# A change to a kernel

A Trainium2 kernel in Tile. Each change is traced through the code before it is run; then its result is given, and at the end why.

## The inputs

From the reference program:

~~~python
D_MODEL = 1024
BATCH = 1
SEQ = 2048
DEPTH = 1
MIX_WIDTH = D_MODEL
ATTN_WIDTH = MIX_WIDTH // 2
SGU_WIDTH = MIX_WIDTH - ATTN_WIDTH
HEAD_DIM = 64
N_Q_HEADS = ATTN_WIDTH // HEAD_DIM
N_KV_HEADS = 2
Q_PER_KV = N_Q_HEADS // N_KV_HEADS
KV_WIDTH = N_KV_HEADS * HEAD_DIM
WINDOW = 128
BLOCK = 128
ROPE_THETA = 500000.0
ROT_DIM = HEAD_DIM // 4
SGU_CHUNK = 128
N_SGU_GROUPS = 4
SGU_GROUP_DIM = SGU_WIDTH // N_SGU_GROUPS
D_FF = -(-8 * D_MODEL // (3 * 256)) * 256
IN_WIDTH = ATTN_WIDTH + 2 * KV_WIDTH + 2 * SGU_WIDTH
LN_EPS = 1e-5
ALPHA = (2.0 * DEPTH) ** 0.25
BETA = (8.0 * DEPTH) ** -0.25
kernel_name = "hybrid_swa_sink_gmlp_deepnorm_block"
_drawn_inputs = setup_inputs
def setup_inputs(seed: int = 0) -> dict:
    key = jax.random.key(seed)
    ks = jax.random.split(key, 24)
    f32 = jnp.float32
    L = DEPTH
    def nrm(k, shape, scale):
        return jax.random.normal(k, shape, f32) * scale
    x = jax.random.normal(ks[0], (BATCH, SEQ, D_MODEL), f32)
    positions = jnp.broadcast_to(jnp.arange(SEQ, dtype=jnp.int32)[None, :], (BATCH, SEQ))
    col_scale = jnp.concatenate([
        jnp.ones((ATTN_WIDTH + KV_WIDTH,), f32),
        jnp.full((KV_WIDTH,), BETA, f32),
        jnp.full((2 * SGU_WIDTH,), BETA, f32)])
    w_in = nrm(ks[1], (L, D_MODEL, IN_WIDTH), D_MODEL ** -0.5) * col_scale
    return {
        "x": x,
        "positions": positions,
        "ln_in_g": 1.0 + nrm(ks[2], (D_MODEL,), 0.02),
        "ln_in_b": nrm(ks[3], (D_MODEL,), 0.02),
        "w_in": w_in,
        "b_in": nrm(ks[4], (L, IN_WIDTH), 0.02),
        "attn_sinks": nrm(ks[5], (L, N_Q_HEADS), 0.5),
        "sgu_ln_g": 1.0 + nrm(ks[6], (L, SGU_WIDTH), 0.02),
        "sgu_ln_b": nrm(ks[7], (L, SGU_WIDTH), 0.02),
        "sgu_w": nrm(ks[8], (L, N_SGU_GROUPS, SGU_CHUNK, SGU_CHUNK), 0.5 * SGU_CHUNK ** -0.5),
        "sgu_b": 1.0 + nrm(ks[9], (L, N_SGU_GROUPS, SGU_CHUNK), 0.1),
        "w_out": nrm(ks[10], (L, MIX_WIDTH, D_MODEL), BETA * MIX_WIDTH ** -0.5),
        "b_out": nrm(ks[11], (L, D_MODEL), 0.02),
        "ln_mix_g": 1.0 + nrm(ks[12], (L, D_MODEL), 0.02),
        "ln_mix_b": nrm(ks[13], (L, D_MODEL), 0.02),
        "w_gate": nrm(ks[14], (L, D_MODEL, D_FF), BETA * D_MODEL ** -0.5),
        "w_up": nrm(ks[15], (L, D_MODEL, D_FF), BETA * D_MODEL ** -0.5),
        "w_down": nrm(ks[16], (L, D_FF, D_MODEL), BETA * D_FF ** -0.5),
        "ln_ffn_g": 1.0 + nrm(ks[17], (L, D_MODEL), 0.02),
        "ln_ffn_b": nrm(ks[18], (L, D_MODEL), 0.02),
    }
def setup_inputs(seed=0):
    import zlib
    import numpy as np
    out = dict(_drawn_inputs(seed))
    spreads = {}
    factors = {'ln_in_g': 2.76,
     'ln_in_b': 2.896,
     'b_in': 6.45,
     'attn_sinks': 64.0,
     'sgu_ln_g': 64.0,
     'sgu_ln_b': 64.0,
     'sgu_b': 4.612,
     'b_out': 11.341,
     'ln_mix_g': 7.935,
     'ln_mix_b': 7.599,
     'ln_ffn_g': 8.228,
     'ln_ffn_b': 8.338}
    for name, (base, spread) in spreads.items():
        noise = np.random.default_rng([zlib.crc32(name.encode()), seed]).standard_normal(out[name].shape)
        drawn = base * np.exp(spread * noise) if base else spread * noise
        out[name] = __import__('jax').numpy.asarray(drawn.astype(out[name].dtype))
    for name, factor in factors.items():
        out[name] = (out[name] * factor).astype(out[name].dtype)
    return out
~~~

## The kernel

This version passes the check below. Parts that the changes do not touch are left out, as marked.

~~~python
from contextlib import ExitStack
import concourse.bass as bass
import concourse.tile as tile
from concourse import mybir
from concourse.masks import make_identity
from concourse._compat import with_exitstack
F32 = mybir.dt.float32
F32R = mybir.dt.float32r
I32 = mybir.dt.int32
U32 = mybir.dt.uint32
AF = mybir.ActivationFunctionType
ALU = mybir.AluOpType
PSUM = bass.MemoryType.PSUM
MAN = {mybir.EngineType.Pool}
DRAM = bass.MemoryType.DRAM
P = 128
S = 2048
D = 1024
NT = S // P
KT = D // P
NQ = 8
NKV = 2
G = NQ // NKV
HD = 64
ROT = 16
HALF = ROT // 2
ATTN = 512
QKV = 768
SGW = 512
NH = SGW // P
DFF = 2816
NF = DFF // P
ALPHA = 2.0 ** 0.25
EPS = 1e-5
NEG = -1e30
SCALE = HD ** -0.5
HTOK = S // 2
HTT = HTOK // P
THETA = 500000.0
GROUPS = ((0, 6), (6, 8), (14, 8))
PI_SAFE = 3.1415925
HALF_PI = 1.5707963267948966
INV_2PI = 0.15915494309189535
MAGIC = 12582912.0
def f32b(ap):
    return ap.bitcast(F32)
def two_pi_parts():
    import math
    from fractions import Fraction
    rest = Fraction("6.283185307179586476925286766559005768394")
    parts = []
    for _ in range(3):
        m, e = math.frexp(float(rest))
        q = Fraction(math.floor(m * 2 ** 11)) * Fraction(2) ** (e - 11)
        parts.append(float(q))
        rest -= q
    return parts + [float(rest)]
@with_exitstack
def hybrid_block(ctx, tc, x, pos, ln_col, ln_in_g, ln_in_b, wqkv, wsu, wsv, b_qkv, b_su, b_sv, sinks,
                 sgu_g, sgu_b, wsT, bs, w_out, b_out, mix_col, mix_g, mix_b, w_gate, w_up, w_down,
                 ffn_g, ffn_b, out):
    nc = tc.nc
    V, A, PL, PE, SP = nc.vector, nc.scalar, nc.gpsimd, nc.tensor, nc.sync
    def pool(stack, name, bufs, **kw):
        return stack.enter_context(tc.tile_pool(name=name, bufs=bufs, reuse_waits="tile", **kw))
    dram = pool(ctx, "dram", 1, space=DRAM)
    mixd = [[dram.tile([P, NH, P], F32, name=f"mix_{i}_{j}") for j in range(2)] for i in range(NT)]
    hTd = [dram.tile([P, 2, KT, 2, P], F32, name=f"hTd_{i}") for i in range(NT // 2)]
    t2d = dram.tile([P, 4, 512], F32, name="t2d")
    hd = [dram.tile([P, D], F32, name=f"hd_{i}") for i in range(NT)]
    vd_ = [dram.tile([P, SGW], F32, name=f"vd_{i}") for i in range(NT)]
    zd = [dram.tile([P, D], F32, name=f"zd_{i}") for i in range(NT)]
    h2d = [dram.tile([P, D], F32, name=f"h2d_{i}") for i in range(NT)]
    h2T = [dram.tile([P, KT, 512], F32, name=f"h2T_{i}") for i in range(NT // 4)]
    aD = [[dram.tile([P, n, HTOK], F32, name=f"aD_{f}_{h}") for h in range(2)] for f, n in GROUPS]
    tD = {nm: dram.tile([P, 4, n, 512], F32, name=f"tD_{nm}")
          for nm, n in [("h0", 4)] + [(f"d{g}", GROUPS[g][1] // 2) for g in range(len(GROUPS))]}
    accd = [[dram.tile([P, D], F32, name=f"accd_{g}_{i}") for i in range(NT)]
# ... lines 79 to 81 left out
    small = pool(ctx, "small", 3)
    front = ExitStack()
    pst = ExitStack()
    bc = {q: pool(ctx, "bc_" + q, 1, side="right") for q in ("b22", "t3")}
    rawp = pool(front, "rawp", 4, side="right")
    bsvp = pool(front, "bsvp", 1, side="right")
    bsv = bsvp.tile([P, SGW], F32, name="bsv")
    wsp = bsvp.tile([P, NH, 2, P], F32R, name="wsp")
    ident = base.tile([P, P], F32, name="ident")
    make_identity(nc, ident)
    nhalf = base.tile([P, 1], F32, name="nhalf")
    V.memset(nhalf, -0.5)
    gcol = base.tile([P, NH], F32, name="gcol")
    bcol = base.tile([P, NH], F32, name="bcol")
    sucol = base.tile([P, NH], F32, name="sucol")
    mcol = base.tile([P, 2, KT], F32, name="mcol")
    lncol = base.tile([P, 2, KT], F32, name="lncol")
    xrs = base.tile([P, NT], F32, name="xrs")
    xnm = base.tile([P, NT], F32, name="xnm")
    def raw(name):
        return rawp.tile([P, D], F32, tag="raw", name=name)
    def bcast(row_ap, name, p=None, tag="cst"):
        t = (p or cst).tile([P, D], F32, tag=tag, name=name)
        SP.dma_start(t, row_ap.partition_broadcast(P))
        return t
    def moments(src, n=D, rs=None):
        c = n // 512
        st = small.tile([P, 2, 6], F32, tag="st", name="st")
        mv = small.tile([P, 2], F32, tag="mv", name="mv")
        ve = small.tile([P, 1], F32, tag="ve", name="ve")
        if rs is None:
            rs = small.tile([P, 1], F32, tag="rs", name="rs")
        for j in range(c):
            V.bn_stats(st[:, j, :], src[:, j * 512:(j + 1) * 512])
        V.bn_aggr(mv, st[:, :c, :])
        V.tensor_scalar(ve, mv[:, 1:2], EPS, None, ALU.add)
        PL.tensor_tensor(rs, ve, nhalf, ALU.pow)
        return mv[:, 0:1], rs
    def normalize(dst, src, n=D):
        mu, rs = moments(src, n)
        V.tensor_scalar(dst, src, mu, rs, ALU.subtract, ALU.mult)
    def x_moments(src, i):
        mu, rs = moments(src, rs=xrs[:, i:i + 1])
        V.tensor_scalar(xnm[:, i:i + 1], mu, rs, -1.0, ALU.mult, ALU.mult)
    def x_normalize(t, i, act=False):
        if act:
            A.activation(t, t, AF.Identity, bias=xnm[:, i:i + 1], scale=xrs[:, i:i + 1])
        else:
            PL.tensor_scalar(t, t, xrs[:, i:i + 1], xnm[:, i:i + 1], ALU.mult, ALU.add)
    def affine(dst, z, g, b, eng=None):
        (eng or PL).tensor_tensor(dst, z, g, ALU.mult)
        (eng or PL).tensor_tensor(dst, dst, b, ALU.add)
    def ln_fused(dst, src, g, b, parts, store):
        mu, rs = moments(src)
        w = D // parts
        for j in range(parts):
            cs = slice(j * w, (j + 1) * w)
            V.scalar_tensor_tensor(dst[:, cs], src[:, cs], mu, g[:, cs], ALU.subtract, ALU.mult)
            V.scalar_tensor_tensor(dst[:, cs], dst[:, cs], rs, b[:, cs], ALU.mult, ALU.add)
            store(cs)
    def split_w(dst_hi, dst_lo, src, hi_eng, lo_eng):
        if hi_eng is A:
            A.activation(dst_hi, src, AF.Copy)
        else:
            hi_eng.tensor_copy(dst_hi, src)
        lo_eng.tensor_tensor(dst_lo, src, f32b(dst_hi), ALU.subtract)
    ps2 = pool(pst, "ps2", 2, space=PSUM)
    ps1 = pool(pst, "ps1", 4, space=PSUM)
    a1 = ExitStack()
    a1w = ExitStack()
    wqp = pool(a1w, "wqp", 1, side="right")
    cst = pool(a1w, "cst", 2, side="right")
    c1 = pool(a1, "c1", 1)
    wk = pool(a1, "wk", 2)
    xt = {}
    def load_x(i):
        t = raw(f"x{i}")
        SP.dma_start(t, x[i * P:(i + 1) * P, :])
        xt[i] = t
    posi = c1.tile([P, NT], I32, name="posi")
    load_x(0)
    load_x(1)
    SP.dma_start(lncol, ln_col)
    SP.dma_start(posi, pos)
    hT = {}
    def x_pair(m):
        for e in range(2):
            hT[2 * m + e] = wk.tile([P, 2, KT, P], F32R, tag="hT", bufs=3, name=f"hT{2 * m + e}")
        for c in range(2):
            ps = ps2.tile([P, 4, 2, P], F32, tag="two", name=f"pst{m}_{c}")
            ks = slice(4 * c, 4 * c + 4)
            for k in range(4):
                for e in range(2):
                    PE.transpose(ps[:, k, e], xt[2 * m + e][:, (4 * c + k) * P:(4 * c + k + 1) * P],
                                 ident)
            for k in range(4):
                kk = 4 * c + k
                A.activation(ps[:, k], ps[:, k], AF.Identity, bias=lncol[:, 1, kk:kk + 1],
                             scale=lncol[:, 0, kk:kk + 1])
            for e in range(2):
                t = hT[2 * m + e]
                A.activation(t[:, 0, ks], ps[:, :, e], AF.Copy)
                V.tensor_tensor(t[:, 1, ks], ps[:, :, e], f32b(t[:, 0, ks]), ALU.subtract)
        for e in range(2):
            SP.dma_start(hTd[m][:, :, :, e, :], f32b(hT[2 * m + e]))
    def x_gain(i):
        t = xt.pop(i)
        PL.tensor_tensor(t, t, g_in, ALU.mult)
        PL.tensor_tensor(t, t, bo, ALU.add)
        SP.dma_start(hd[i], t)
    wq = [wqp.tile([P, 2, QKV], F32R, name=f"wq{k}") for k in range(KT)]
    rwq = {}
    def load_wq(k):
        tag, bufs = (("pT", 2), ("pT", 2), ("hl", 2), ("hl", 2), ("qs", 2), ("qs", 2),
                     ("qT", 1), ("hT", 3))[k]
        rwq[k] = wk.tile([P, QKV], F32, tag=tag, bufs=bufs, name=f"rq{k}")
        SP.dma_start(rwq[k], wqkv[:, k, :])
    def split_wq(k):
        split_w(wq[k][:, 0, :], wq[k][:, 1, :], rwq[k], A, V)
    for k in range(KT):
        load_wq(k)
    load_x(2)
    load_x(3)
    g_in = bcast(ln_in_g, "g_in")
    bo = bcast(ln_in_b, "bo")
    bot = bcast(b_out, "bot", wk, "pT")
    bqkv = c1.tile([P, QKV], F32, name="bqkv")
    SP.dma_start(bqkv, b_qkv.partition_broadcast(P))
    sink = c1.tile([P, NQ], F32, name="sink")
    SP.dma_start(sink, sinks.partition_broadcast(P))
    nsink = c1.tile([P, NQ], F32, name="nsink")
    SP.dma_start(bsv, b_sv.partition_broadcast(P))
    SP.dma_start(sucol, b_su)
    SP.dma_start(gcol, sgu_g)
    SP.dma_start(bcol, sgu_b)
    SP.dma_start(mcol, mix_col)
    cos2 = c1.tile([P, NT, 2, HALF], F32, name="cos2")
    sin2 = c1.tile([P, NT, 2, HALF], F32, name="sin2")
    def rotary():
        inv = c1.tile([P, HALF], F32, name="inv")
        for j in range(HALF):
            PL.memset(inv[:, j:j + 1], THETA ** (-2.0 * j / ROT))
        posf = c1.tile([P, NT], F32, name="posf")
        V.tensor_copy(posf, posi)
        ang = c1.tile([P, NT, HALF], F32, name="ang")
        V.tensor_tensor(ang, posf.unsqueeze(2).broadcast_to([P, NT, HALF]),
                        inv.unsqueeze(1).broadcast_to([P, NT, HALF]), ALU.mult)
        kk = c1.tile([P, NT, HALF], F32, name="kk")
        kh = c1.tile([P, NT, HALF], F32R, name="kh")
        kl = c1.tile([P, NT, HALF], F32, name="kl")
        parts = two_pi_parts()
        for r in range(2):
            V.tensor_scalar(kk, ang, INV_2PI, MAGIC, ALU.mult, ALU.add)
            V.tensor_scalar(kk, kk, -MAGIC, None, ALU.add)
            if r == 0:
                V.tensor_copy(kh, kk)
                V.tensor_tensor(kl, kk, f32b(kh), ALU.subtract)
            for j, c in enumerate(parts):
                if r == 0 and j < 3:
                    V.scalar_tensor_tensor(ang, f32b(kh), -c, ang, ALU.mult, ALU.add)
                    V.scalar_tensor_tensor(ang, kl, -c, ang, ALU.mult, ALU.add)
                else:
                    V.scalar_tensor_tensor(ang, kk, -c, ang, ALU.mult, ALU.add)
        V.tensor_scalar(ang, ang, PI_SAFE, -PI_SAFE, ALU.min, ALU.max)
        A.activation(sin2[:, :, 1, :], ang, AF.Sin)
        A.activation(kk, ang, AF.Abs)
        V.tensor_scalar(kk, kk, -1.0, HALF_PI, ALU.mult, ALU.add)
        A.activation(cos2[:, :, 0, :], kk, AF.Sin)
        V.tensor_copy(cos2[:, :, 1, :], cos2[:, :, 0, :])
        V.tensor_scalar(sin2[:, :, 0, :], sin2[:, :, 1, :], -1.0, None, ALU.mult)
    def qbias():
        V.scalar_tensor_tensor(bo, bot, 1.0 / ALPHA, bo, ALU.mult, ALU.add)
        V.tensor_scalar(nsink, sink, -1.0, None, ALU.mult)
    curm = c1.tile([P, P], F32, name="curm")
    PL.memset(curm, 1.0)
    PL.affine_select(curm, curm, pattern=[[-1, P]], compare_op=ALU.is_ge, fill=0.0,
                     base=0, channel_multiplier=1)
    curb = curm.bitcast(U32).unsqueeze(1).broadcast_to([P, G, P])
    kT = c1.tile([P, NKV, 2, 3, P], F32R, name="kT")
    vd, vf = {}, {}
    qTt = {}
    pproj = {}
    def inproj(i, c0, c1_, nm):
        ps = ps1.tile([P, 512], F32, tag="one", name=f"p{nm}{i}")
        t = hT[i]
        for k in range(KT):
            for n, (a, b) in enumerate(((0, 0), (0, 1), (1, 0))):
                PE.matmul(ps[:, :c1_ - c0], t[:, a, k, :], wq[k][:, b, c0:c1_],
                          start=(k == 0 and n == 0), stop=(k == KT - 1 and n == 2))
        pproj[i, nm] = ps
    qks = {}
    NR = NQ + 2 * NKV
    def kv_post(i):
        ps = pproj.pop((i, "kv"))
        t = wk.tile([P, NR * HD + P], F32, tag="qs", name=f"qkv{i}")
        kk = [v_.rearrange("p (g d) -> p g d", g=NKV).unsqueeze(2).broadcast_to([P, NKV, 2, HD])
              for v_ in (ps[:, :P], bqkv[:, ATTN:ATTN + P])]
        V.tensor_tensor(t[:, ATTN:NR * HD].rearrange("p (g e d) -> p g e d", g=NKV, e=2), *kk,
                        ALU.add)
        V.tensor_tensor(t[:, NR * HD:], ps[:, P:2 * P], bqkv[:, ATTN + P:], ALU.add)
        qks[i] = t
    def v_post(i):
        v = qks[i][:, NR * HD:]
        t = wk.tile([P, 2, NKV, 2, HD], F32R, tag="vd", bufs=3, name=f"vd{i}")
        src = [v]
        if i:
            dv = wk.tile([P, P], F32, tag="dv", bufs=1, name=f"dv{i}")
            V.tensor_tensor(dv, v, vf.pop(i - 1), ALU.subtract)
            src.append(dv)
        vf[i] = v
        for c, v_ in enumerate(src):
            v_ = v_.rearrange("p (g d) -> p g d", g=NKV)
            A.activation(t[:, c, :, 0], v_, AF.Copy)
            V.tensor_tensor(t[:, c, :, 1], v_, f32b(t[:, c, :, 0]), ALU.subtract)
        vd[i] = t
    def q_post(i):
        ps = pproj.pop((i, "q"))
        t = qks[i]
        V.tensor_tensor(t[:, :ATTN], ps, bqkv[:, :ATTN], ALU.add)
        rot = t[:, :NR * HD].rearrange("p (h d) -> p h d", d=HD)[:, :, :ROT]
        rot = rot.rearrange("p h (a b) -> p h a b", a=2)
        t1 = wk.tile([P, NR, 2, HALF], F32, tag="rt1q", bufs=1, name=f"rt1_{i}")
        t2 = wk.tile([P, NR, 2, HALF], F32, tag="rt2q", bufs=1, name=f"rt2_{i}")
        cb = cos2[:, i].unsqueeze(1).broadcast_to([P, NR, 2, HALF])
        sb = sin2[:, i].unsqueeze(1).broadcast_to([P, NR, 2, HALF])
        V.tensor_tensor(t1, rot, cb, ALU.mult)
        V.tensor_tensor(t2, rot[:, :, ::-1, :], sb, ALU.mult)
        V.tensor_tensor(rot, t1, t2, ALU.add)
    def k_transpose(i):
        pk = ps1.tile([P, 512], F32, tag="one", name=f"pk{i}")[:, :NKV * P]
        for g in range(NKV):
            c = (NQ + 2 * g) * HD
            PE.transpose(pk[:, g * P:(g + 1) * P], qks[i][:, c:c + P], ident)
        pk = pk.rearrange("p (g t) -> p g t", g=NKV)
        r = i % 3
        A.activation(kT[:, :, 0, r, :], pk, AF.Copy)
        V.tensor_tensor(kT[:, :, 1, r, :], pk, f32b(kT[:, :, 0, r, :]), ALU.subtract)
    def q_transpose(i):
        pq = ps1.tile([P, 512], F32, tag="one", name=f"pq{i}")
        for j in range(NQ // 2):
            PE.transpose(pq[:, j * P:(j + 1) * P], qks[i][:, j * P:(j + 1) * P], ident)
        qks.pop(i)
        qT = wk.tile([P, 2, NQ // 2, P], F32R, tag="qT", bufs=1, name=f"qT{i}")
        for e in range(2):
            own, other = slice(e * HD, (e + 1) * HD), slice((1 - e) * HD, (2 - e) * HD)
            hi = qT[own, e].rearrange("p h t -> p (h t)")
            A.activation(hi, pq[own], AF.Copy)
            V.tensor_tensor(qT[other, e].rearrange("p h t -> p (h t)"), pq[own], f32b(hi),
                            ALU.subtract)
        qTt[i] = qT
    pr = {}
    def scores(i):
        qT = qTt.pop(i)
        r = i % 3
        blocks = slice(r, r + 1) if i == 0 else (slice(0, 3, 2) if r == 0 else slice(r - 1, r + 1))
        cur = 1 if r or i == 0 else 0
        mx = wk.tile([P, NQ], F32, tag="mx", name=f"mx{i}")
        nm = wk.tile([P, NQ], F32, tag="nm", name=f"nm{i}")
        sm = wk.tile([P, NQ], F32, tag="sm", name=f"sm{i}")
        es = wk.tile([P, NQ], F32, tag="es", name=f"es{i}")
        pbs = []
        for g in range(NKV):
            ps = ps2.tile([P, G, 2, P], F32, tag="two", name=f"ps{i}_{g}")
            pb = wk.tile([P, G, P], F32, tag="pb", bufs=3, name=f"pb{i}_{g}")
            for j in range(G):
                for a in range(2):
                    PE.matmul(ps[:, j, 1:] if i == 0 else ps[:, j], qT[:, j % 2, (g * G + j) // 2, :],
                              kT[:, g, a, blocks], start=(a == 0), stop=(a == 1))
            if i == 0:
                PL.memset(pb, NEG)
            else:
                A.activation(pb, ps[:, :, 1 - cur], AF.Copy)
            V.copy_predicated(pb, curb, ps[:, :, cur])
            gs = slice(g * G, (g + 1) * G)
            V.tensor_reduce(mx[:, gs], pb, op=ALU.max, axis=mybir.AxisListType.X)
            pbs.append(pb)
        V.scalar_tensor_tensor(nm, mx, -SCALE, nsink, ALU.mult, ALU.min)
        V.tensor_tensor(es, sink, nm, ALU.add)
        for h in range(NQ):
            pb = pbs[h // G][:, h % G, :]
            A.activation(pb, pb, AF.Exp, bias=nm[:, h:h + 1], scale=SCALE,
                         accum_out=sm[:, h:h + 1])
        A.activation(es, es, AF.Exp)
        pr[i] = (pbs, sm, es)
    def softmax(i):
        pbs, sm, es = pr[i]
        V.tensor_tensor(sm, sm, es, ALU.add)
        V.reciprocal(sm, sm)
        for g, pb in enumerate(pbs):
            gs = slice(g * G, (g + 1) * G)
            PL.tensor_tensor(pb, pb, sm[:, gs].unsqueeze(2).broadcast_to([P, G, P]), ALU.mult)
    pT = {}
    def p_transpose(i):
        for g, pb in enumerate(pr.pop(i)[0]):
            ps = ps1.tile([P, G * P], F32, tag="one", name=f"pt{i}_{g}")
            for j in range(G):
                PE.transpose(ps[:, j * P:(j + 1) * P], pb[:, j, :], ident)
            hl = wk.tile([P, 2, G * P], F32R, tag="hl", name=f"hl{i}_{g}")
            A.activation(hl[:, 0], ps, AF.Copy)
            V.tensor_tensor(hl[:, 1], ps, f32b(hl[:, 0]), ALU.subtract)
            t = wk.tile([P, 2, G * P], F32R, tag="pT", name=f"pT{i}_{g}")
            PL.affine_select(t.rearrange("p a (j t) -> p (a j) t", j=G),
                             f32b(hl).rearrange("p a (j t) -> p (a j) t", j=G),
                             pattern=[[0, 2 * G], [1, P]], compare_op=ALU.is_ge, fill=0.0,
                             base=0, channel_multiplier=-1)
            pT[i, g] = (hl, t)
    ats = {}
    def pv(i, g):
        if g == 0:
            ats[i] = wk.tile([P, NH, P], F32, tag="at", name=f"at{i}")
        at = ats[i]
        t = pT.pop((i, g))
        po = ps1.tile([P, G * P], F32, tag="one", name=f"po{i}_{g}")
        ops = [(t[1], vd[0], 0)] if i == 0 else [(t[0], vd[i - 1], 0), (t[1], vd[i], 1)]
        n = 0
        for w, vt, c in ops:
# ... lines 398 to 401 left out
        lo = wk.tile([HD, G * P], F32, tag="plo", name=f"plo{i}_{g}")
        A.activation(lo, po[HD:P, :], AF.Copy)
        V.tensor_tensor(at[g * HD:(g + 1) * HD].rearrange("p k t -> p (k t)"), po[0:HD, :], lo,
                        ALU.add)
        if g == NKV - 1:
            SP.dma_start(mixd[i][0], ats.pop(i))
    wsvt = [bc[q].tile([P, 2, 4, SGW], F32R, tag="b", name=f"wsv_{q}") for q in ("b22", "t3")]
    wsv_t = [wsvt[k // 4][:, :, k % 4, :] for k in range(KT)]
    def load_wsv(j):
        r = wk.tile([P, 2, SGW], F32, tag="rq", bufs=1, name=f"rsv{j}")
        SP.dma_start(r, wsv[:, 2 * j:2 * j + 2, :])
        t = wsvt[j // 2][:, :, 2 * (j % 2):2 * (j % 2) + 2]
        split_w(t[:, 0], t[:, 1], r, A, PL if j % 2 else V)
    GT = 2
    NG = NT // GT
    hTg = {}
    sgp = []
    def load_hT(gi):
        t = sgp[gi > 0 and gi % 2 == 0].tile([P, 2, KT, GT * P], F32R, name=f"hTg{gi}", tag="hTg")
        PL.dma_start(t, hTd[gi].rearrange("p a k e t -> p a k (e t)"))
        for i in range(gi * GT, (gi + 1) * GT):
            if i > 3:
                zf[i] = sgp[1].tile([P, SGW], F32, tag="zf", bufs=4, name=f"zf{i}")
                SP.dma_start(zf[i], vd_[i])
        hTg[gi] = t
    def load_h0(e):
        hT[NT + e] = wk.tile([P, 2, KT, P], F32R, tag="hT", bufs=3, name=f"h0_{e}")
        PL.dma_start(hT[NT + e], hTd[e // 2][:, :, :, e % 2, :])
    zf = {}
    rsu = []
    def load_rsu():
        for j in range(4):
            t = (sgp[0].tile([P, 2, SGW], F32, tag="rsu", name=f"rsu{j}") if j % 2 else
                 wk.tile([P, 2, SGW], F32, tag="rq", bufs=1, name=f"rsu{j}"))
            rsu.append(t)
            SP.dma_start(t, wsu[:, 2 * j:2 * j + 2, :])
    rwst = []
    def load_ws():
        rws = raw("rws").rearrange("p (a h t) -> p a h t", a=2, h=NH)
        SP.dma_start(rws[:, 0], wsT)
        SP.dma_start(rws[:, 1], bs.partition_broadcast(P))
        PL.affine_select(rws[:, 0], rws[:, 0], pattern=[[0, NH], [1, P]], compare_op=ALU.is_ge,
                         fill=0.0, base=0, channel_multiplier=-1)
        split_w(wsp[:, :, 0], wsp[:, :, 1], rws[:, 0], V, V)
        rwst.append(rws)
    wsu_t = []
    def load_wsu():
        for k in range(KT):
            t = sgp[0].tile([P, 2, SGW], F32R, tag=f"wsu{k}", name=f"wsu{k}")
            split_w(t[:, 0, :], t[:, 1, :], rsu[k // 2][:, k % 2, :], A, V)
            wsu_t.append(t)
    zz = {}
    pvs = {}
    def sgu_v_mm(i):
        t = hT.pop(NT + i if i < 4 else i)
        pv_ = ps1.tile([P, SGW], F32, tag="one", name=f"psv{i}")
        for k in range(KT):
            for n, (a, b) in enumerate(((0, 0), (0, 1), (1, 0))):
                PE.matmul(pv_, t[:, a, k, :], wsv_t[k][:, b, :],
                          start=(k == 0 and n == 0), stop=(k == KT - 1 and n == 2))
        pvs[i] = pv_
    def sgu_v_post(i):
        gv = (sgp[1].tile([P, SGW], F32, tag="zf", bufs=4, name=f"gv{i}") if 1 < i < 4 else
              wk.tile([P, SGW], F32, tag="gv", name=f"gv{i}"))
        V.tensor_tensor(gv, pvs.pop(i), bsv, ALU.add)
        A.activation(gv, gv, AF.Gelu)
        normalize(gv, gv, SGW)
        if i < 4:
            z_split(i, gv)
        else:
            SP.dma_start(vd_[i], gv)
    def z_split(i, src):
        if i < 2:
            z = rawp.tile([P, 2, SGW], F32R, tag="raw", name=f"z{i}")
        else:
            z = sgp[1].tile([P, 2, SGW], F32R, tag="z", bufs=2, name=f"z{i}")
        split_w(z[:, 0, :], z[:, 1, :], src, A, V)
        zz[i] = z
    uu = {}
    def sgu_u(gi, hh):
        t = hTg[gi] if hh == 0 else hTg.pop(gi)
        if gi == 0 and hh == 0:
            uu[gi] = raw("u0").rearrange("p (h t) -> p h t", h=NH)
        elif hh == 0:
            uu[gi] = up.tile([P, NH, GT * P], F32, tag="u", name=f"u{gi}")
        u = uu[gi]
        pu = ps1.tile([P, 2, GT * P], F32, tag="one", name=f"pu{gi}_{hh}")
        for j in range(2):
            h = 2 * hh + j
            hs = slice(h * P, (h + 1) * P)
            for k in range(KT):
                for n, (a, b) in enumerate(((0, 0), (1, 0), (0, 1))):
                    PE.matmul(pu[:, j, :], wsu_t[k][:, a, hs], t[:, b, k, :],
                              start=(k == 0 and n == 0), stop=(k == KT - 1 and n == 2))
        for j in range(2):
            h = 2 * hh + j
            A.activation(u[:, h, :], pu[:, j, :], AF.Gelu, bias=sucol[:, h:h + 1])
    def sgu_mix(gi):
        sg = sgp[1].tile([P, NH, GT, P], F32, tag="sg", bufs=2, name=f"sg{gi}")
        zs_ = [zz.pop(gi * GT + e) for e in range(GT)]
        for hh in range(NH // 2):
            pm = ps2.tile([P, 2, GT, 2, P], F32, tag="two", name=f"pm{gi}_{hh}")
            for j in range(2):
                h = 2 * hh + j
                hs = slice(h * P, (h + 1) * P)
                for e in range(GT):
                    for a in range(2):
                        PE.matmul(pm[:, j, e].rearrange("p b t -> p (b t)"), zs_[e][:, a, hs],
                                  wsp[:, h].rearrange("p b t -> p (b t)"),
                                  start=(a == 0), stop=(a == 1))
            for b in range(2):
                for j in range(2):
                    h = 2 * hh + j
                    o = sg[:, h] if b else cc[:, h, :].unsqueeze(1).broadcast_to([P, GT, P])
                    V.scalar_tensor_tensor(sg[:, h], pm[:, j, :, b, :], gcol[:, h:h + 1], o,
                                           ALU.mult, ALU.add)
        return sg
    def sgu_gate(gi, sg):
        s2 = sg.rearrange("p h e t -> p h (e t)")
        V.tensor_tensor(s2, s2, uu[gi], ALU.mult)
        for e in range(GT):
            PL.dma_start(mixd[gi * GT + e][1], sg[:, :, e, :])
    KVC = (ATTN, QKV, "kv")
    QC = (0, ATTN, "q")
    a1m = ExitStack()
    a1m.enter_context(tc.manual_schedule(engines=MAN))
    x_moments(xt[0], 0)
    x_normalize(xt[0], 0, True)
    x_moments(xt[1], 1)
    x_normalize(xt[1], 1, True)
    x_pair(0)
    for k in range(4):
        split_wq(k)
    rotary()
    for k in range(4, KT):
        split_wq(k)
    qbias()
    x_gain(0)
    x_gain(1)
    load_x(4)
    load_x(5)
    inproj(0, *KVC)
    inproj(0, *QC)
    for i in (2, 3):
        x_moments(xt[i], i)
        x_normalize(xt[i], i, True)
    kv_post(0)
    v_post(0)
    q_post(0)
    inproj(1, *KVC)
    inproj(1, *QC)
    k_transpose(0)
    q_transpose(0)
    x_pair(1)
    kv_post(1)
    v_post(1)
    q_post(1)
    x_gain(2)
    x_gain(3)
    x_moments(xt[4], 4)
    x_normalize(xt[4], 4)
    for i in range(NT):
        if i + 3 == NT:
            load_h0(0)
        scores(i)
        if i + 2 < NT:
            inproj(i + 2, *KVC)
        if i + 1 < NT:
            k_transpose(i + 1)
            q_transpose(i + 1)
        if i + 2 < NT:
            kv_post(i + 2)
            inproj(i + 2, *QC)
            softmax(i)
            q_post(i + 2)
        if i % 2 and i + 3 < NT:
            x_pair((i + 3) // 2)
        if 3 < i + 2 < NT:
            sgu_v_mm(i + 2)
        if i + 3 == NT:
            load_h0(1)
            a1w.close()
            a2w = ExitStack()
            sgp.append(pool(a2w, "sgr", 1, side="right"))
        if i + 2 == NT:
            load_rsu()
# ... lines 588 to 600 left out
        if i + 5 < NT:
            x_moments(xt[i + 5], i + 5)
        p_transpose(i)
        if 0 < i < NT - 1:
            pv(i - 1, 0)
            pv(i - 1, 1)
        if i + 2 < NT:
            v_post(i + 2)
        if 3 < i + 2 < NT:
            sgu_v_post(i + 2)
        if i + 5 < NT:
            x_normalize(xt[i + 5], i + 5)
        if i % 2 and i + 3 < NT:
            x_gain(i + 3)
            x_gain(i + 4)
        if i < 2:
            load_wsv(2 * i)
            load_wsv(2 * i + 1)
        if i + 6 < NT:
            load_x(i + 6)
    load_h0(3)
    sgu_v_post(1)
    sgu_u(0, 1)
    sgu_v_mm(2)
    pv(NT - 1, 0)
    pv(NT - 1, 1)
    sgu_v_mm(3)
    a1.close()
    bc.update({q: pool(ctx, "bc_" + q, 1) for q in ("b11", "t1", "t2")})
    a2 = ExitStack()
    sgp.append(pool(a2, "sgl", 1))
    c2 = pool(a2, "c2", 1)
    up = pool(a2, "up", 2)
    cc = c2.tile([P, NH, P], F32, name="cc")
    def sgu_bias():
        rws = rwst[0]
        ones = c2.tile([P, P], F32, name="ones")
        V.memset(ones, 1.0)
        prs = ps1.tile([P, 512], F32, tag="one", name="prs")
        PE.matmul(prs, ones, rws[:, 0].rearrange("p h t -> p (h t)"), start=True, stop=True)
        for h in range(NH):
            V.scalar_tensor_tensor(cc[:, h, :], prs[:, h * P:(h + 1) * P], bcol[:, h:h + 1],
                                   rws[:, 1, h, :], ALU.mult, ALU.add)
    def wo_quarter(q, k0, n):
        kk, c = {"b11": (0, 0), "b12": (0, 1), "b21": (1, 0), "b22": (1, 1)}[q]
        r0 = (4 * kk + k0) * P
        return w_out[r0:r0 + n * P, c * 512:(c + 1) * 512].rearrange("(k p) c -> p k c", p=P)
    wo_t = {}
    def wo_early(k0):
# ... lines 650 to 653 left out
        for nm, d, a, b in (("b11", "b11", None, None), ("t1", "b11", "b12", "b11"),
                            ("t2", "b11", "b22", "b11"), ("t3", "b12", "b22", "b12"),
                            ("b22", "b22", None, None)):
            if a:
                V.tensor_tensor(r[d], r[a], r[b], ALU.subtract)
            if k0 == 0:
                wo_t[nm] = bc[nm].tile([P, 2, 4, 512], F32R, tag="b", name=f"{nm}t_o")
            t = wo_t[nm][:, :, k0:k0 + 2]
            split_w(t[:, 0], t[:, 1], r[d], A, V)
            if nm == "t2":
                SP.dma_start(t2d[:, k0:k0 + 2], r[d])
    for gi in range(NG):
        if gi + 1 < NG:
            load_hT(gi + 1)
        if gi == 0:
            a1m.close()
        for i in range(gi * GT, (gi + 1) * GT):
            if gi == 1:
                sgu_v_post(i)
            elif gi:
                z_split(i, zf.pop(i))
        if gi:
            sgu_u(gi, 0)
        else:
            sgu_bias()
        sg = sgu_mix(gi)
        if gi:
            sgu_u(gi, 1)
        sgu_gate(gi, sg)
        if gi in (2, 4):
            wo_early(gi - 2)
    a2.close()
    a2w.close()
    pst.close()
    front.close()
    wr = pool(ctx, "wr", 7, side="right")
    ot = pool(ctx, "ot", 4, side="right")
# ... lines 691 to 693 left out
    bc.update({q: pool(ctx, "bc_" + q, 1) for q in ("b21", "t4")})
    oo = ExitStack()
    trp = pool(oo, "trp", 2)
    CHAIN = (("a11", "X", True), ("s1", "Z", True), ("s2", "X", False), ("s4", "Z", False),
             ("s3", "X", False), ("a12", "Y", True), ("a22", "X", False))
    TQ = ("t1", "t3", "t2", "t4")
    BOF = {"a11": "b11", "s1": "t1", "s2": "t2", "a12": "b21", "s3": "t3", "s4": "b22",
           "a22": "t4"}
    def raw8(name):
        return rp.tile([P, 2 * D], F32, tag="raw8", name=name)
    def split2(t, src, sl=None):
        hi, lo = (t[:, 0], t[:, 1]) if sl is None else (t[:, 0, sl], t[:, 1, sl])
        A.activation(hi, src, AF.Copy)
        V.tensor_tensor(lo, src, f32b(hi), ALU.subtract)
    class Left:
        def __init__(self, name, blocks, nk):
            self.name, self.b, self.nk, self.t, self.f = name, blocks, nk, {}, {}
        def temp(self, nm):
            t = st.tile([P, 4, P], F32, tag="s", name=f"{nm}_{self.name}")
            self.f[nm] = t[:, :self.nk, :]
            return self.f[nm]
        def make(self, p):
# ... lines 716 to 728 left out
            elif p == "s3":
                s = self.temp("s3")
                V.tensor_tensor(s, a11, a21, ALU.subtract)
            else:
                s = self.f["s2"]
                V.tensor_tensor(s, a12, s, ALU.subtract)
            t = wr.tile([P, 2, 4, P], F32R, tag="w", name=f"w{p}_{self.name}")
            split2(t, s, slice(0, self.nk))
            self.t[p] = t
    class Right:
        def __init__(self, name, load, nk, pre=False):
            self.name, self.load, self.nk, self.t, self.r = name, load, nk, {}, {}
            self.pre = pre
        def get(self, q):
            if q not in self.r:
                t = raw8(f"{q}_{self.name}").rearrange("p (k t) -> p k t", k=4)[:, :self.nk, :]
                if q in TQ:
                    SP.dma_start(t, tD[self.name][:, TQ.index(q)])
                else:
                    self.load(q, t)
                self.r[q] = t
            return self.r[q]
        def fetch(self):
            for q in ("b11", "t1", "t2") if self.pre else ("b11", "b12", "b22"):
                self.get(q)
        def halves(self):
            return [slice(k, min(k + 2, self.nk)) for k in range(0, self.nk, 2)]
        def split(self, nm, src):
            t = bc[nm].tile([P, 2, 4, 512], F32R, tag="b", name=f"{nm}t_{self.name}")
            for ks in self.halves():
                A.activation(t[:, 0, ks], src[:, ks], AF.Copy)
                V.tensor_tensor(t[:, 1, ks], src[:, ks], f32b(t[:, 0, ks]), ALU.subtract)
            self.t[nm] = t
        def diff(self, dst, a, b):
            for ks in self.halves():
                V.tensor_tensor(dst[:, ks], a[:, ks], b[:, ks], ALU.subtract)
        def make(self, p):
# ... lines 766 to 768 left out
            if self.pre:
                self.split(q, self.get(q))
                order = [BOF[x_] for x_, _, _ in CHAIN]
                n = order.index(q) + 3
                if n < len(order):
                    self.get(order[n])
# ... lines 775 to 795 left out
            elif q == "b22":
                src = r["b22"]
            else:
                src = r["t2"]
                self.diff(src, self.get("b21"), src)
            self.split(q, src)
    def combine(nm, load, k):
        t = raw8(f"tc_{nm}_{k}").rearrange("p (q t) -> p q t", q=4)
        for n, q in enumerate(("b11", "b12", "b22", "b21")):
            load(q, t[:, n:n + 1], slice(k, k + 1))
        V.tensor_tensor(t[:, 0], t[:, 1], t[:, 0], ALU.subtract)
        V.tensor_tensor(t[:, 1], t[:, 2], t[:, 1], ALU.subtract)
        V.tensor_tensor(t[:, 2], t[:, 2], t[:, 0], ALU.subtract)
        V.tensor_tensor(t[:, 3], t[:, 3], t[:, 2], ALU.subtract)
        PL.dma_start(tD[nm][:, :, k, :], t)
    def unit(name, nk, left, right, hooks, after=None):
        bank = {}
        for n, (p, x_, first) in enumerate(CHAIN):
            if first:
                bank[x_] = psf.tile([P, 512], F32, tag="f", name=f"{x_}_{name}")
            lt, rt = left.t[p], right.t[BOF[p]]
            for k in range(nk):
                for m, (a, b) in enumerate(((0, 0), (0, 1), (1, 0))):
                    PE.matmul(bank[x_], lt[:, a, k, :], rt[:, b, k, :],
                              start=(first and k == 0 and m == 0),
                              stop=(k == nk - 1 and m == 2), skip_group_check=True)
            hooks[p](bank[x_])
            if after:
                after(p)
    def load_m(j):
        t = raw8(f"rm{j}").rearrange("p (e a c) -> p e a c", e=2, a=2)
        for e in range(2):
            for a in range(2):
                SP.dma_start(t[:, e, a], mixd[2 * j + e][a].rearrange("p k t -> p (k t)"))
        v = t.rearrange("p e a (k t) -> p e a k t", k=4)
        return Left(f"o{j}", (v[:, 0, 0], v[:, 0, 1], v[:, 1, 0], v[:, 1, 1]), 4)
    def o_right():
        r = Right("o", lambda q, t: SP.dma_start(t, wo_quarter(q, 0, 4)), 4)
        r.t.update(wo_t)
        r.get("b21")
        r.r["t2"] = raw8("t2_o").rearrange("p (k t) -> p k t", k=4)
        SP.dma_start(r.r["t2"], t2d)
        return r
    hacc, zs = {}, {}
    def load_h(j):
        hacc[j] = []
        for e in range(2):
            t = ot.tile([P, D], F32, tag="o", name=f"hb{j}_{e}")
            SP.dma_start(t, hd[2 * j + e])
            hacc[j].append(t)
    def add_block(ac, seen, first, e, c, ps):
        s = ac[e][:, c * 512:(c + 1) * 512]
        if first and (e, c) not in seen:
            V.scalar_tensor_tensor(s, s, ALPHA, ps, ALU.mult, ALU.add)
        else:
            V.tensor_tensor(s, ps, s, ALU.add)
        seen.add((e, c))
    def block_hooks(ac, first, done):
        seen = set()
        def add(e, c, ps):
            add_block(ac, seen, first, e, c, ps)
        def y(ps):
            add(0, 0, ps)
            done(0)
        def x4(ps):
            add(1, 0, ps)
            done(1)
# ... lines 863 to 865 left out
    def o_hooks(j):
        ac = hacc.pop(j)
        def done(e):
            i = 2 * j + e
            mu, rs = moments(ac[e])
            nmr = small.tile([P, 1], F32, tag="nmr", name=f"nmr{i}")
            V.tensor_scalar(nmr, mu, rs, -1.0, ALU.mult, ALU.mult)
            A.activation(ac[e], ac[e], AF.Identity, bias=nmr, scale=rs)
            PL.dma_start(zd[i], ac[e])
            zs[i] = ac[e]
        return block_hooks(ac, True, done)
    def z_transpose(i):
        z = zs.pop(i)
        for j in range(2):
            ps = psf.tile([P, 512], F32, tag="f", name=f"ph{i}_{j}")
            tr = trp.tile([P, 4, P], F32, tag="tr", name=f"tr{i}_{j}")
# ... lines 882 to 884 left out
            for k in range(4):
                kk = 4 * j + k
                A.activation(tr[:, k], ps[:, k * P:(k + 1) * P], AF.Identity,
                             bias=mcol[:, 1, kk:kk + 1], scale=mcol[:, 0, kk:kk + 1])
            PL.dma_start(h2T[i // 4][:, 4 * j:4 * j + 4, (i % 4) * P:(i % 4 + 1) * P], tr)
    def z_affine(i):
        t = ot.tile([P, D], F32, tag="o", name=f"za{i}")
        SP.dma_start(t, zd[i])
        affine(t, t, fg[0], fg[1])
        PL.dma_start(h2d[i], t)
    def load_w(h, f):
        t = raw8(f"rw{h}_{f}").rearrange("p (a c) -> p a c", a=2)
        SP.dma_start(t[:, 0], w_gate[f])
        SP.dma_start(t[:, 1], w_up[f])
        v = t.rearrange("p a (b k c) -> p a b k c", b=2, k=4)
        return Left(f"{h}_{f}", (v[:, 0, 0], v[:, 0, 1], v[:, 1, 0], v[:, 1, 1]), 4)
    def h_load(h):
        def load(q, t, ks=slice(0, 4)):
            c, kk = {"b11": (0, 0), "b12": (1, 0), "b21": (0, 1), "b22": (1, 1)}[q]
            SP.dma_start(t, h2T[2 * h + c][:, 4 * kk + ks.start:4 * kk + ks.stop, :])
        return load
    def h_right(h):
        return Right(f"h{h}", h_load(h), 4, h == 0)
    def gu_hooks(h, f):
        v = {}
        def keep(nm, ps):
            if nm != "x2":
                t = ot.tile([P, 2, 512], F32, tag="o", name=f"{nm}_{h}_{f}")
                v[nm] = t[:, 0]
                if nm == "x1":
                    v["x2"], v["o"] = t[:, 1], t
            A.activation(v[nm], ps, AF.Copy)
        def add(nm, ps):
            V.tensor_tensor(v[nm], ps, v[nm], ALU.add)
        def y(ps):
            add("x1", ps)
            A.activation(v["x1"], v["x1"], AF.Silu)
        def z2(ps):
            add("x2", ps)
            A.activation(v["x2"], v["x2"], AF.Silu)
        def x3(ps):
            add("z1", ps)
            V.tensor_tensor(v["x2"], v["z1"], v["x2"], ALU.mult)
        def x4(ps):
            V.tensor_tensor(v["x1"], ps, v["x1"], ALU.mult)
            g, e = fpos[f]
            PL.dma_start(aD[g][h][:, e, :], v["o"].rearrange("p a t -> p (a t)"))
        return {"a11": lambda ps: keep("x1", ps), "s1": lambda ps: keep("z1", ps),
                "s2": lambda ps: keep("x2", ps), "a12": y, "s3": x3, "s4": z2, "a22": x4}
    def load_a(g, j):
        nk = GROUPS[g][1] // 2
        t = raw8(f"ra{g}_{j}").rearrange("p (e t) -> p e t", e=8)[:, :2 * nk]
        SP.dma_start(t, aD[g][j // 4][:, :, (j % 4) * 256:(j % 4 + 1) * 256])
        return Left(f"d{g}_{j}", (t[:, :nk, :P], t[:, nk:, :P], t[:, :nk, P:], t[:, nk:, P:]), nk)
    def d_load(g):
        f0, n = GROUPS[g]
        nk = n // 2
        def load(q, t, ks=slice(0, nk)):
            kk, c = {"b11": (0, 0), "b12": (0, 1), "b21": (1, 0), "b22": (1, 1)}[q]
            SP.dma_start(t, w_down[f0 + kk * nk + ks.start:f0 + kk * nk + ks.stop, :,
                                   c * 512:(c + 1) * 512].rearrange("f p c -> p f c"))
        return load
    def d_right(g):
        return Right(f"d{g}", d_load(g), GROUPS[g][1] // 2, True)
    dacc = {}
    def load_acc(g, j):
        dacc[g, j] = []
        for e in range(2):
            t = ot.tile([P, D], F32, tag="o", name=f"da{g}_{j}_{e}")
            SP.dma_start(t, (h2d if g == 0 else accd[g - 1])[2 * j + e])
            dacc[g, j].append(t)
    def d_hooks(g, j):
        ac = dacc.pop((g, j))
        def done(e):
            i = 2 * j + e
            if g + 1 < len(GROUPS):
                PL.dma_start(accd[g][i], ac[e])
            else:
                last = i == NT - 1
                ln_fused(ac[e], ac[e], fg[0], fg[1], 2 if last else 1,
                         lambda cs: PL.dma_start(out[i * P:(i + 1) * P, cs], ac[e][:, cs]))
        return block_hooks(ac, g == 0, done)
# ... lines 967 to 969 left out
    def load_left(u):
        return {"o": lambda _, j: load_m(j), "g": load_w, "d": load_a}[u[0]](*u[1:])
    def load_right(u):
        return {"o": lambda _: o_right(), "g": h_right, "d": d_right}[u[0]](u[1])
    def load_out(u):
        if u[0] == "o":
            load_h(u[2])
        elif u[0] == "d":
            load_acc(*u[1:])
    ORDER = [p for p, _, _ in CHAIN]
# ... lines 980 to 999 left out
        def after(p):
            if not last:
                lefts[n + 1].make(p)
            if new:
                rights[n + 1].make(p)
            if u in forms and p in ("s2", "a12"):
                for nm, k in forms[u][p == "a12":][:1]:
                    combine(nm, h_load(0) if nm == "h0" else d_load(int(nm[1])), k)
            if 0 < n <= NT // 2 and p in ("s4", "a12"):
                z_transpose(2 * (n - 1) + (p == "a12"))
# ... lines 1010 to 1024 left out
def kernel(**inputs):
# ... lines 1026 to 1028 left out
    def arr(n):
        return np.asarray(inputs[n])
    def kp(w):
        return w.reshape(KT, P, -1).transpose(1, 0, 2)
# ... lines 1033 to 1067 left out
    for name, a in data.items():
        a = np.ascontiguousarray(a)
        arrays[f"in_{name}"] = a
        args.append(nc.dram_tensor(f"in_{name}", a.shape, mybir.dt.from_np(a.dtype),
                                   kind="ExternalInput").ap())
    args.append(nc.dram_tensor("out_0", (S, D), F32, kind="ExternalOutput").ap())
# ... lines 1074 to 1078 left out
~~~

## The check

Each version is built for the chip and then run in the instruction-level simulator with its race detector on. The run must end, and the outputs must be finite and agree with the reference within bounds. A version can fail by a data race, a semaphore race, a deadlock, NaN or inf, wrong values, a read of memory that it has not written, or a refusal by the build. The simulator fills memory that was never written with NaN and refuses most reads of bytes that still belong to an earlier tile. Tile gives a tile its slot at its first write; tiles of one tag take their slots in the order in which the code first writes them, while other ready work may be reordered; a deadlock over slots is found when the kernel is built.

## Change 1, to the kernel above

~~~diff
--- before.py
+++ after.py
@@ -101,7 +101,7 @@
     def raw(name):
         return rawp.tile([P, D], F32, tag="raw", name=name)
     def bcast(row_ap, name, p=None, tag="cst"):
-        t = (p or cst).tile([P, D], F32, tag=tag, name=name)
+        t = (p or cst).tile([P, D], F32, tag=tag, name=name, **({"bufs": 1} if tag == "rq" else {}))
         SP.dma_start(t, row_ap.partition_broadcast(P))
         return t
     def moments(src, n=D, rs=None):
@@ -120,14 +120,17 @@
     def normalize(dst, src, n=D):
         mu, rs = moments(src, n)
         V.tensor_scalar(dst, src, mu, rs, ALU.subtract, ALU.mult)
-    def x_moments(src, i):
-        mu, rs = moments(src, rs=xrs[:, i:i + 1])
-        V.tensor_scalar(xnm[:, i:i + 1], mu, rs, -1.0, ALU.mult, ALU.mult)
-    def x_normalize(t, i, act=False):
-        if act:
+    def x_stats(src, i):
+        return moments(src, rs=xrs[:, i:i + 1])[0]
+    def x_moments(src, i, mu=None):
+        if mu is None:
+            mu = x_stats(src, i)
+        V.tensor_scalar(xnm[:, i:i + 1], mu, xrs[:, i:i + 1], -1.0, ALU.mult, ALU.mult)
+    def x_normalize(t, i, eng=None):
+        if eng is A:
             A.activation(t, t, AF.Identity, bias=xnm[:, i:i + 1], scale=xrs[:, i:i + 1])
         else:
-            PL.tensor_scalar(t, t, xrs[:, i:i + 1], xnm[:, i:i + 1], ALU.mult, ALU.add)
+            (eng or PL).tensor_scalar(t, t, xrs[:, i:i + 1], xnm[:, i:i + 1], ALU.mult, ALU.add)
     def affine(dst, z, g, b, eng=None):
         (eng or PL).tensor_tensor(dst, z, g, ALU.mult)
         (eng or PL).tensor_tensor(dst, dst, b, ALU.add)
@@ -164,10 +167,12 @@
     SP.dma_start(lncol, ln_col)
     SP.dma_start(posi, pos)
     hT = {}
-    def x_pair(m):
+    def x_pair(m, between=None):
         for e in range(2):
             hT[2 * m + e] = wk.tile([P, 2, KT, P], F32R, tag="hT", bufs=3, name=f"hT{2 * m + e}")
         for c in range(2):
+            if between and c:
+                between()
             ps = ps2.tile([P, 4, 2, P], F32, tag="two", name=f"pst{m}_{c}")
             ks = slice(4 * c, 4 * c + 4)
             for k in range(4):
@@ -196,20 +201,20 @@
                      ("qT", 1), ("hT", 3))[k]
         rwq[k] = wk.tile([P, QKV], F32, tag=tag, bufs=bufs, name=f"rq{k}")
         SP.dma_start(rwq[k], wqkv[:, k, :])
-    def split_wq(k):
-        split_w(wq[k][:, 0, :], wq[k][:, 1, :], rwq[k], A, V)
+    def split_wq(k, eng=None):
+        split_w(wq[k][:, 0, :], wq[k][:, 1, :], rwq[k], eng or A, V)
     for k in range(KT):
         load_wq(k)
     load_x(2)
     load_x(3)
-    g_in = bcast(ln_in_g, "g_in")
-    bo = bcast(ln_in_b, "bo")
-    bot = bcast(b_out, "bot", wk, "pT")
     bqkv = c1.tile([P, QKV], F32, name="bqkv")
     SP.dma_start(bqkv, b_qkv.partition_broadcast(P))
     sink = c1.tile([P, NQ], F32, name="sink")
     SP.dma_start(sink, sinks.partition_broadcast(P))
     nsink = c1.tile([P, NQ], F32, name="nsink")
+    g_in = bcast(ln_in_g, "g_in")
+    bo = bcast(ln_in_b, "bo")
+    bot = bcast(b_out, "bot", wk, "rq")
     SP.dma_start(bsv, b_sv.partition_broadcast(P))
     SP.dma_start(sucol, b_su)
     SP.dma_start(gcol, sgu_g)
@@ -231,6 +236,8 @@
         kl = c1.tile([P, NT, HALF], F32, name="kl")
         parts = two_pi_parts()
         for r in range(2):
+            if r:
+                yield
             V.tensor_scalar(kk, ang, INV_2PI, MAGIC, ALU.mult, ALU.add)
             V.tensor_scalar(kk, kk, -MAGIC, None, ALU.add)
             if r == 0:
@@ -249,8 +256,9 @@
         A.activation(cos2[:, :, 0, :], kk, AF.Sin)
         V.tensor_copy(cos2[:, :, 1, :], cos2[:, :, 0, :])
         V.tensor_scalar(sin2[:, :, 0, :], sin2[:, :, 1, :], -1.0, None, ALU.mult)
+    def res_bias():
+        V.scalar_tensor_tensor(bo, bot, 1.0 / ALPHA, bo, ALU.mult, ALU.add)
     def qbias():
-        V.scalar_tensor_tensor(bo, bot, 1.0 / ALPHA, bo, ALU.mult, ALU.add)
         V.tensor_scalar(nsink, sink, -1.0, None, ALU.mult)
     curm = c1.tile([P, P], F32, name="curm")
     PL.memset(curm, 1.0)
@@ -407,11 +415,13 @@
             SP.dma_start(mixd[i][0], ats.pop(i))
     wsvt = [bc[q].tile([P, 2, 4, SGW], F32R, tag="b", name=f"wsv_{q}") for q in ("b22", "t3")]
     wsv_t = [wsvt[k // 4][:, :, k % 4, :] for k in range(KT)]
+    rsv = {}
     def load_wsv(j):
-        r = wk.tile([P, 2, SGW], F32, tag="rq", bufs=1, name=f"rsv{j}")
-        SP.dma_start(r, wsv[:, 2 * j:2 * j + 2, :])
+        rsv[j] = wk.tile([P, 2, SGW], F32, tag="pT" if j < 2 else "hl", name=f"rsv{j}")
+        SP.dma_start(rsv[j], wsv[:, 2 * j:2 * j + 2, :])
+    def split_wsv(j):
         t = wsvt[j // 2][:, :, 2 * (j % 2):2 * (j % 2) + 2]
-        split_w(t[:, 0], t[:, 1], r, A, PL if j % 2 else V)
+        split_w(t[:, 0], t[:, 1], rsv.pop(j), A, PL if j % 2 else V)
     GT = 2
     NG = NT // GT
     hTg = {}
@@ -497,7 +507,7 @@
             h = 2 * hh + j
             A.activation(u[:, h, :], pu[:, j, :], AF.Gelu, bias=sucol[:, h:h + 1])
     def sgu_mix(gi):
-        sg = sgp[1].tile([P, NH, GT, P], F32, tag="sg", bufs=2, name=f"sg{gi}")
+        sg = up.tile([P, NH, GT, P], F32, tag="sg", name=f"sg{gi}")
         zs_ = [zz.pop(gi * GT + e) for e in range(GT)]
         for hh in range(NH // 2):
             pm = ps2.tile([P, 2, GT, 2, P], F32, tag="two", name=f"pm{gi}_{hh}")
@@ -521,49 +531,72 @@
         V.tensor_tensor(s2, s2, uu[gi], ALU.mult)
         for e in range(GT):
             PL.dma_start(mixd[gi * GT + e][1], sg[:, :, e, :])
+    REST = (8, 10, 11, 12)
     KVC = (ATTN, QKV, "kv")
     QC = (0, ATTN, "q")
     a1m = ExitStack()
     a1m.enter_context(tc.manual_schedule(engines=MAN))
-    x_moments(xt[0], 0)
-    x_normalize(xt[0], 0, True)
-    x_moments(xt[1], 1)
-    x_normalize(xt[1], 1, True)
-    x_pair(0)
-    for k in range(4):
-        split_wq(k)
-    rotary()
-    for k in range(4, KT):
-        split_wq(k)
-    qbias()
-    x_gain(0)
-    x_gain(1)
+    a1s = ExitStack()
+    a1s.enter_context(tc.manual_schedule(engines={mybir.EngineType.Activation,
+                                                  mybir.EngineType.DVE}))
+    mu0 = x_stats(xt[0], 0)
+    mu1 = x_stats(xt[1], 1)
+    x_moments(None, 0, mu0)
+    x_normalize(xt[0], 0, A)
+    x_moments(None, 1, mu1)
+    x_normalize(xt[1], 1, V)
+    split_wq(0)
+    split_wq(1)
+    split_wq(2, PL)
+    split_wq(3, PL)
+    def more_wq():
+        split_wq(4, PL)
+        split_wq(5, PL)
+    x_pair(0, more_wq)
+    split_wq(6)
+    split_wq(7)
+    for j in range(4):
+        load_wsv(j)
     load_x(4)
     load_x(5)
     inproj(0, *KVC)
     inproj(0, *QC)
-    for i in (2, 3):
-        x_moments(xt[i], i)
-        x_normalize(xt[i], i, True)
+    mu2 = x_stats(xt[2], 2)
+    mu3 = x_stats(xt[3], 3)
+    x_moments(None, 2, mu2)
+    x_normalize(xt[2], 2, A)
+    x_moments(None, 3, mu3)
+    x_normalize(xt[3], 3, V)
+    inproj(1, *KVC)
+    inproj(1, *QC)
+    rt_ = rotary()
+    next(rt_)
+    def more_rot():
+        for _ in rt_:
+            pass
+    x_pair(1, more_rot)
+    qbias()
     kv_post(0)
     v_post(0)
     q_post(0)
-    inproj(1, *KVC)
-    inproj(1, *QC)
     k_transpose(0)
     q_transpose(0)
-    x_pair(1)
     kv_post(1)
     v_post(1)
     q_post(1)
-    x_gain(2)
-    x_gain(3)
+    a1s.close()
+    for i in range(4):
+        xt.pop(i)
     x_moments(xt[4], 4)
     x_normalize(xt[4], 4)
+    res_bias()
     for i in range(NT):
         if i + 3 == NT:
             load_h0(0)
         scores(i)
+        if i == 0:
+            for j in range(4):
+                split_wsv(j)
         if i + 2 < NT:
             inproj(i + 2, *KVC)
         if i + 1 < NT:
@@ -613,9 +646,11 @@
         if i % 2 and i + 3 < NT:
             x_gain(i + 3)
             x_gain(i + 4)
-        if i < 2:
-            load_wsv(2 * i)
-            load_wsv(2 * i + 1)
+        if i in REST:
+            e = REST.index(i)
+            load_x(e)
+            x_normalize(xt[e], e)
+            x_gain(e)
         if i + 6 < NT:
             load_x(i + 6)
     load_h0(3)
~~~

### Trace

1. Hunks, in order.
- `bcast`: `bufs=1` when the tag is "rq".
- `x_moments` split into `x_stats` plus the xnm line; `x_normalize` takes an engine.
- `x_pair` gets a `between` callback before its second half.
- `split_wq` gets an engine for the hi part; `bqkv`, `sink` loads move ahead; `bot` moves from tag pT to rq.
- `rotary` becomes a generator; `res_bias` is cut from `qbias`.
- `load_wsv` is split: loads into pT (j<2) or hl, splits later.
- `sg` moves from `sgp[1]` to `up`.
- The prelude is reordered under `manual_schedule` for Activation and DVE; `x_gain(0..3)` leaves it.
- The loop gains `split_wsv` at i=0 and, at i in (8, 10, 11, 12), a reload, normalise and gain of x0..x3.

2. Statistics. Does each xnm column still see its own mean? `mu0` and `mu1` are live together, then `mu2` and `mu3`; the "mv" tag of `small` has 3 buffers. mv of x3 reuses the slot of mv of x0, whose last reader `x_moments(None, 0, mu0)` precedes it in code. `xrs[:, i:i+1]` is written by the Pool `pow` in `moments` before the xnm line reads it. Order and slots are sound.

3. New operands. `x_normalize(xt[1], 1, V)` is a VectorE `tensor_scalar` with two `[P, 1]` scalars, both fp32; the Trainium skill says two such scalars must share a dtype, which they do. `split_wq(2, PL)` runs `PL.tensor_copy` from fp32 SBUF to an F32R SBUF tile. GpSimd cannot touch PSUM, but `rwq` and `wq` are SBUF. Writing F32R from Pool is already done by `affine_select` into `pT`. The lo part subtracts the hi that was actually stored, so the pair is right if the store rounds as F32R does.

4. Tag hT, 3 buffers. First writes: rq7, hT0, hT1, then hT2 and hT3 in `x_pair(1)`. hT2 needs rq7 gone: `split_wq(7)` precedes. hT3 needs hT0 gone: its readers are the DMA into `hTd[0]` and `inproj(0, ...)`, both earlier in code. `inproj(0)` needs all eight `wq` tiles, and `split_wq(6)`, `split_wq(7)` stand before it. On ACT and DVE, now fixed in code order, no instruction waits on a later one of the same engine here.

5. PSUM. ps1 has 4 buffers: kv0, q0, kv1, q1 now all stay live across `x_pair(1)`. Is a fifth asked for before one is freed? `x_pair` uses ps2 "two". The next "one" is pk0 in `k_transpose(0)`, after `kv_post(0)` has read kv0; pq0 takes q0's slot after `q_post(0)`. In the loop, kv2 takes a slot whose readers are in the prelude. ps2's pst1_0 and pst1_1 follow pst0_0 and pst0_1. Four tiles exactly fit four slots.

6. Rotary. `next(rt_)` runs setup and r=0 and stops at the yield; `more_rot` runs from r=1 through both Sin calls and the sin2 and cos2 copies. It is called inside `x_pair(1, more_rot)` at c=1, before `q_post(0)`, the first reader of cos2 and sin2. `kk`, `ang` and `parts` survive in the generator. The `inv` memset on Pool comes after the pow of x3 and before its DVE reader. Complete before use.

7. Tags pT, hl, qs, qT, rq. pT: rq0, rq1, then rsv0, rsv1, then pT0_0. hl: rq2, rq3, then rsv2, rsv3, then hl0_0. rsv0 follows `split_wq(0)`; the `split_wsv(j)` readers at i=0 come before `p_transpose(0)` in the same trip. Sizes: rsv is 2*512*4 = 4096 bytes, the same as `[P, 2, G*P]`. qkv0 and qkv1 follow the splits of rq4 and rq5. `bot` in rq is 1024*4 = 4096 bytes, read by `res_bias`, then replaced by the even `rsu` tiles at the end. `wsvt` is filled at i=0 and first read by `sgu_v_mm(4)` at i=2.

8. Biases. `bo` receives `bot/ALPHA` in `res_bias`, after the prelude; could an `x_gain` read the bare `bo`? The first is now `x_gain(4)` at i=1, later in code, and the write to `bo` and the read are on one tile, so they are ordered. `nsink` is still made in `qbias` before `scores(0)`.

9. The removed gains, and slots of "raw" (4). x0..x3 are popped after `x_pair(1)`; x4 and x5 take the slots of x0 and x1 after `x_pair(0)`'s transposes. At i=0 x6 follows x2. At i=7, `x_gain(10)`, `x_gain(11)` run, then x13 loads: live x12, x13. At i=8 x0 reloads, then x14: four live. At i=9 `x_gain(12)`, `x_gain(13)` free two before x15. At i=10 x1 joins x14 and x15; at i=11 x14 and x15 are gained, then x2; at i=12 x3. Each reloaded tile is normalised on Pool with columns 0..3 of xrs and xnm, which nothing rewrites, then gained once and stored to `hd[e]`. All four rows of blocks are covered: REST.index gives 0, 1, 2, 3.

10. Does the reload outlive `g_in` and `bo`? Their pool `cst` closes with `a1w.close()` at i+3 == NT, i = 13. The last use is `x_gain(3)` at i=12. Pool is in code order, and any tile of the new `sgr` pool that lies on their bytes waits on release of those tiles. `hd[e]` is read only by `load_h` in the later phase. The persistent raw tiles (rws, z0, z1, u0) are placed partly in lines left out (588 to 600); x3 is transient, with its Pool work and store needing none of them. z0 cannot precede the h0 load of i=13, so they cannot fill all four slots before x3.

11. `sg` in `up`: two buffers of 4*2*128*4 = 4096 bytes, as before; `up` and `sgl` are both left pools of `a2`, so the sum is unchanged. `up` is created before the first printed `sgu_mix`.

12. Nested `manual_schedule`: `a1s` opens inside `a1m` and closes before it, on other engines. Fixed code order deadlocks only if some wait points forward in code; steps 4, 5, 7 and 9 found each slot release ahead of its reuse. At i=0 Pool runs the pb memsets, then `split_wsv(1)` and `(3)`, then `softmax`, each fed by earlier code.

13. No fault met. The riskiest new access is the reload of x0..x3 through the 4 raw slots with `bo` and `g_in` near their pool's end; it is closed by `x_gain(e)` at i=12 against `a1w.close()` at i=13. What remains is builder behaviour for nested manual scheduling and Pool's F32R copy. The forecast is a pass.

Verdict before the run: it passes the check (chance of passing: 85 in 100).

### Result

The version passed the check. It also gave the right result on a Trainium2 chip.

## Why change 1 passed

A near version deadlocked:

~~~text
DeadlockException: Deadlock detected!
Tile rsu2_3888 (needed by I-3889, InstDMACopy from kernel.py::447) is waiting for a slot of tag 'rq' of pool 'wk' (bufs=1); all of that tag's slots are held by rsu0_3884.
Tile x8_1257 (needed by I-1258, InstDMACopy from kernel.py::162) is waiting for a slot of tag 'raw' of pool 'rawp' (bufs=4); all of that tag's slots are held by x4_405, x5_407, x6_823, x7_1043.
Tile pT0_1_809 (needed by I-810, InstTensorScalarAffineSelect from kernel.py::391) is waiting for a slot of tag 'pT' of pool 'wk' (bufs=2); all of that tag's slots are held by pT0_0_799, rsv1_399.
[cut]
~~~

From that version to this one:

~~~diff
--- before.py
+++ after.py
@@ -595,4 +595,7 @@
             load_h0(0)
         scores(i)
+        if i == 0:
+            for j in range(4):
+                split_wsv(j)
         if i + 2 < NT:
             inproj(i + 2, *KVC)
@@ -639,7 +642,4 @@
         if 3 < i + 2 < NT:
             sgu_v_post(i + 2)
-        if i < 2:
-            split_wsv(2 * i)
-            split_wsv(2 * i + 1)
         if i + 5 < NT:
             x_normalize(xt[i + 5], i + 5)
~~~

The place most easily broken is tag `pT` with its two slots. `load_wsv` puts rsv0 and rsv1 there, and `p_transpose(0)` then wants both for pT0_0 and pT0_1. What keeps it right is `split_wsv(j)` for all four j directly after `scores(0)`.

The rule comes from the code and the message: `MAN` holds Pool to code order, and pT0_1's first writer is `PL.affine_select`. For odd j the lo part of `split_wsv` also runs on Pool (`PL if j % 2 else V`). In the near version it stood after `p_transpose(0)`. So the select waits for rsv1's slot, while rsv1's last reader queues behind that select on the same Pool.

The message shows this: pT0_1, needed by a TensorScalarAffineSelect, waits while the slots are "held by pT0_0_799, rsv1_399". rsv0 is gone; its split uses only A and V, which after `a1s.close()` could likely be reordered ahead. The x8 line, held by x4 to x7, is likely a consequence: `x_normalize` and `x_gain` run on the stuck Pool. The rsu2 line is likely a consequence too.

In this version the Pool parts of rsv1 and rsv3 precede both selects in code order.

The trace in hindsight. The forecast was right. Step 7 decided it: "the `split_wsv(j)` readers at i=0 come before `p_transpose(0)`". Step 12 adds the Pool order that makes this matter: pb memsets, then the splits of 1 and 3, then softmax. Step 13 ranked the reload of x0..x3 as the riskiest access; the near deadlock's cycle lay in `pT` and Pool order, and the raw slots are only listed as waiting. Step 10 rested partly on left-out lines for the placing of rws and u0. The pass settles the open doubts of step 13, the nested `manual_schedule` and the Pool copy into F32R, and the chip also gave the right result.

To carry over. When staging tiles borrow a tag whose next tiles are first written on an engine held to code order, check that every reader of the staging tiles on that same engine stands earlier in code than the first writes that need the staging tiles' slots.
